# A change to a kernel

A Trainium2 kernel in raw Bass. Each change is traced through the code before it is run; then its result is given, and at the end why.

## The inputs

From the reference program:

~~~python
D_MODEL = 1024
BATCH = 1
SEQ = 512
DEPTH = 2
GRID_W = 64
CTX_LEN = 256
EPS = 1e-6
POOL_WINDOWS = (2, 4, 8, 16)
POOL_GROUPS = len(POOL_WINDOWS)
POOL_GROUP_DIM = D_MODEL // 8
POOL_WIDTH = POOL_GROUPS * POOL_GROUP_DIM
SGU_HEADS = 4
SGU_HEAD_DIM = D_MODEL // 8
SGU_WIDTH = SGU_HEADS * SGU_HEAD_DIM
CHUNK = 128
AB_IN = 2 * POOL_WIDTH + 3 * SGU_WIDTH
AB_MIX = POOL_WIDTH + SGU_WIDTH
FNET_HEADS = 4
FNET_HEAD_DIM = D_MODEL // 8
FNET_WIDTH = FNET_HEADS * FNET_HEAD_DIM
MLA_HEADS = 8
QK_NOPE = 64
QK_ROPE = 32
V_DIM = 64
Q_LORA = D_MODEL // 4
KV_LORA = D_MODEL // 8
MLA_WIDTH = MLA_HEADS * V_DIM
CD_IN = 2 * FNET_WIDTH + Q_LORA + KV_LORA + QK_ROPE + MLA_WIDTH
CD_MIX = FNET_WIDTH + MLA_WIDTH
ROPE_AXIS = QK_ROPE // 2
ROPE_BASE = 10000.0
Q_BLOCK = 128
ALPHA = (2 * DEPTH) ** 0.25
BETA = (8 * DEPTH) ** -0.25
N_EVEN = (DEPTH + 1) // 2
N_ODD = DEPTH // 2
CHUNK_2 = 64
HEAD_DIM = 64
N_HEADS_TOTAL = D_MODEL // HEAD_DIM
N_HEADS_B = N_HEADS_TOTAL // 4
def setup_inputs(seed=0):
    out = dict(first_inputs(seed))
    for name, value in second_inputs(seed + 1).items():
        if name != "x":
            out[name + "_2"] = value
    return out
def setup_inputs(seed=0):
    import zlib
    import numpy as np
    out = dict(_drawn_inputs(seed))
    spreads = {}
    factors = {'ctx': 8.0,
     'c_ctx': 5.279,
     'ab_b_mod': 8.0,
     'ab_pool_scale': 8.0,
     'ab_sgu_b': 8.0,
     'cd_b_mod': 8.0,
     'cd_q_norm': 8.0,
     'cd_kv_norm': 8.0,
     'cd_w_q_up': 6.632,
     'diff_lambda_k1_2': 8.0,
     'rel_bias_2': 2.681}
    for name, (base, spread) in spreads.items():
        noise = np.random.default_rng([zlib.crc32(name.encode()), seed]).standard_normal(out[name].shape)
        drawn = base * np.exp(spread * noise) if base else spread * noise
        out[name] = __import__('jax').numpy.asarray(drawn.astype(out[name].dtype))
    for name, factor in factors.items():
        out[name] = (out[name] * factor).astype(out[name].dtype)
    return out
~~~

## The kernel

This version passes the check below. Parts that the changes do not touch are left out, as marked.

~~~python
from contextlib import ExitStack
import math
import numpy as np
import concourse.bass as bass
from concourse import mybir
F32 = mybir.dt.float32
F32R = mybir.dt.float32r
ACT = mybir.ActivationFunctionType
ALU = mybir.AluOpType
AX = mybir.AxisListType
P = 128
D = 1024
KT = D // P
L = 512
LC = 256
LA = L + LC
NT = L // P
NC = LC // P
BANK = 512
# ... lines 20 to 23 left out
HALO = 8
FF = 2816
FT = FF // P
# ... lines 27 to 30 left out
CW = 256
RANGES = ((0, L), (L, LC))
HALVES = ((0, L // 2), (L // 2, L // 2))
# ... lines 34 to 41 left out
MIX_CHUNKS = [(("A", 0), ((0, P), (384, P))), (("C", 0), ((1920, P), (2304, P))), (("V", 0), ((768, 256),)),
              (("A", 1), ((P, P), (512, P))), (("B", 0), ((1152, P), (1408, P))), (("V", 1), ((1024, P), (2688, P))),
              (("C", 1), ((2048, P), (2432, P))), (("V", 2), ((2816, 256),)), (("V", 3), ((1664, 256),)),
              (("C", 2), ((2176, P), (2560, P))), (("B", 1), ((1280, P), (1536, P))), (("A", 2), ((256, P), (640, P)))]
ROPE_AT, ZERO_AT = (2, 0, 3, 1), (None, 1, 2, 0)
# ... lines 47 to 52 stand in the diff
AB_STEPS = [("turn", 5), ("made", 0, 0, 0), ("made", 0, 1, 0), ("mod", 8), ("v", 6, 4), ("v", 6, 5), ("end", 6), ("split", 7),
            ("group", 0, 0, 1), ("group", 0, 1, 1), ("end", 0), ("split", 1), ("sgu_w",), ("mod", 9)]
# ... lines 55 to 74 left out
    def mark(self, event):
        self.count += self.step
        self.values[event] = self.count
        return self.sem, self.step
# ... lines 79 to 87 left out
class Ring:
    def __init__(self, slots):
        self.slots, self.at = list(slots), 0
    def take(self):
        self.at += 1
        return self.slots[(self.at - 1) % len(self.slots)]
# ... lines 94 to 114 left out
    for layer in range(DEPTH):
# ... lines 116 to 157 left out
MIX_ENGINES = {"chunk": "pe", "project": "pe", "project_v": "pe", "keep": "act", "keep_v": "act", "projected": "pe", "out": "pe", "out_end": "act dve pool", "widen": "pe",
# ... lines 159 to 174 left out
    at = {letter: iter([step for step in steps if engine in MIX_ENGINES[step[0]].split()]) for letter, steps in mix_streams().items()}
    order = [next(at[letter]) for letter in MIX_LETTERS[engine]]
    assert all(next(rest, None) is None for rest in at.values())
    return order
PLAN, CHUNK = weight_plan()
# ... lines 180 to 183 left out
def build(nc, A, out):
    ctx = ExitStack()
    names = [0]
    def sb(scope, name, shape, dt=F32):
        names[0] += 1
        return scope.enter_context(nc.sbuf_tensor(f"{name}_{names[0]}", shape, dt))
    with ctx:
        signals = []
        def signal(name, step=1):
            signals.append(Signal(ctx.enter_context(nc.semaphore(name)), step))
            return signals[-1]
        vecs_landed, ident_landed = signal("vectors_landed", 16), signal("ident_landed", 16)
        x_landed, ctx_landed = [signal(f"x_landed_{i}", 16) for i in range(NT)], signal("ctx_landed", 16)
        raw_landed = [signal(f"raw_landed_{i}", 16) for i in range(2)]
# ... lines 198 to 207 left out
        psum_full = signal("psum_full")
        w_hi_made, silu_c_made, mod_row_made = signal("w_hi_made"), signal("silu_c_made"), signal("mod_row_made")
# ... lines 210 to 215 left out
        silu_made, ff_hi_made, mix_kept = signal("silu_made"), signal("ff_hi_made"), signal("mix_kept")
# ... lines 217 to 221 left out
        cols_made, mod_made, w_lo_made = signal("cols_made"), signal("mod_made"), signal("w_lo_made")
        scale_made, part_made, h_lo_made = signal("one_plus_scale_made"), signal("scaled_by_dve"), signal("h_lo_made")
        sgu_w_turned, diag_made, v_stats = signal("sgu_w_turned"), signal("gate_diag_made"), signal("v_stats_made")
        v_normed, u_gated_made, mixed = signal("v_normed"), signal("u_gated_made"), signal("mixed")
        biased, residual, kept_dve = signal("variance_biased"), signal("residual_step"), signal("latent_kept_by_dve")
# ... lines 227 to 232 stand in the diff
        consts_set, zeroed, pooled = signal("consts_set"), signal("pool_in_zeroed"), signal("pooled")
        rsqrt_made, ln_made, masked, stick_cut = (signal(n) for n in ("rsqrt_made", "ln_made", "band_masked", "stick_masked"))
        bank_of, freed = {}, {}
        psum = ctx.enter_context(nc.psum_tensor("psum", [P, 8 * BANK], F32))
        def bank(b, n=BANK, off=0):
            return psum[:, b * BANK + off:b * BANK + off + n]
        def full(event, n=BANK, off=0):
            return bank(bank_of.get(event, 0), n, off)
        def rows(event, p0, p1, n=BANK, off=0):
# ... lines 242 to 259 stand in the diff
        vec_rows = sb(vec_scope, "vec_rows", [NVEC, P])
        vec_scope.close()
        ctx_parts = ExitStack()
        ctx_hi, ctx_lo = sb(ctx_parts, "ctx_hi", [P, KT, LC], F32R), sb(ctx_parts, "ctx_lo", [P, KT, LC], F32R)
# ... lines 264 to 268 left out
        wide = [sb(ctx, "wide", [P, D]) for _ in range(2)]
        post_g, pre_g = sb(ctx, "post_g", [P, D]), sb(ctx, "pre_g", [P, D])
        first = ExitStack()
# ... lines 272 to 331 left out
        cd.close()
        cd_tail = ExitStack()
        cd_g, cd_b = sb(cd_tail, "g_row", [P, D]), sb(cd_tail, "b_row", [P, D])
# ... lines 335 to 340 stand in the diff
        ffn_scope.close()
        mix, mix_tail = ExitStack(), ExitStack()
# ... lines 343 to 381 left out
            return row.rearrange("p (m r) -> p r m", r=2)
        def tokens(h, k, off, n):
# ... lines 384 to 389 stand in the diff
        slot_of, slot_before, last_in, turns = {}, {}, {}, 0
        for key, c in CHUNK.items():
# ... lines 392 to 397 left out
        def weights(key):
            nk, n = shape_of(CHUNK[key])
# ... lines 400 to 438 left out
        def work_free(event):
# ... lines 440 to 452 left out
                return rope_step[was]
            return h_lo_made[was]
# ... lines 455 to 461 stand in the diff
            def raws_to(end):
                while loaded[0] < min(end + 1, len(PLAN)):
                    c = loaded[0]
                    name, layer, kind, c0, n, _ = PLAN[c]
                    nk, width = shape_of(c)
                    if kind == "rows":
                        src = A[name][layer][c0:c0 + 2 * P, :]
                    elif kind == "pieces":
                        src = A[name][layer][:, c0[-1][0]:c0[-1][0] + c0[-1][1]]
                    else:
                        src = A[name][layer][:, c0:c0 + n]
                    dst = raw[c % 2][:, 0:nk * width].rearrange("p (k n) -> p k n", k=nk)
                    if c > 1:
                        before = key_of[c - 2]
                        if before[0] == "mod":
                            sp.wait_ge(*psum_full["modp", before[1]])
                        else:
                            sp.wait_ge(*w_lo_made[before])
                    if kind == "pieces" and len(c0) == 2:
                        first_piece = A[name][layer][:, c0[0][0]:c0[0][0] + P]
                        sp.dma_start(dst[:, :, 0:P], first_piece.rearrange("(k p) n -> p k n", p=P)).then_inc(*raw_landed[c % 2].mark(("first", c)))
                        dst = dst[:, :, P:CW]
# ... lines 484 to 487 left out
            for name, k in VECS:
                src = A[name]
                while len(src.shape) > 1:
                    src = src.rearrange("a b -> (a b)") if len(src.shape) == 2 else src.rearrange("a b c -> (a b c)")
# ... lines 492 to 500 left out
            def late(m):
                s = m % 3 if m < 12 else 0
                before = m - 1 if m > 12 else m - 3
# ... lines 504 to 606 left out
        def tensor_program(pe):
            holder = {}
            rot = Ring(range(8))
            def claim(b, event):
                if b in holder:
                    pe.wait_ge(*freed.get(holder[b], (psum_full.sem, 1)))
                holder[b] = event
                bank_of[event] = b
                return b
            def done(m, event):
                m.then_inc(*psum_full.mark(event))
            def mm(o, lhsT, rhs, start, stop):
                return pe.matmul(o, lhsT, rhs, start=start, stop=stop, skip_group_check=True)
            def mm3(o, st_hi, st_lo, mv_hi, mv_lo, start, stop):
                mm(o, st_hi, mv_hi, start, False)
                mm(o, st_hi, mv_lo, False, False)
                return mm(o, st_lo, mv_hi, False, stop)
# ... lines 624 to 626 left out
            def end(key):
                psum_full.values["used", key] = psum_full.count
# ... lines 629 to 687 left out
            def down(s, nk, hi, lo, ready, follow):
                chunks = nk // 2
                last = [chunks - TAIL + c for c in range(TAIL)]
                for c in range(chunks - TAIL):
                    begin((s, c))
                    for i in range(NT):
                        m = down_part(s, nk, hi, lo, c, i, i * P, ready, c == 0)
                    done(m, ("chunk", s, c))
                    end((s, c))
                for i in range(NT):
                    order = last if i or chunks == TAIL else [last[0], last[2], last[3], last[1]]
                    for n, c in enumerate(order):
                        if i == 0:
                            pe.wait_ge(*w_lo_made[s, c])
                        m = down_part(s, nk, hi, lo, c, i, i * P, ready, chunks == TAIL and n == 0)
                        if s == "cd" and i == n == 0:
                            attn_turns()
                        if n == TAIL - 1:
                            done(m, ("y", s, i))
                        elif i == NT - 1:
                            done(m, ("tail", s, c))
                        if i == NT - 1:
                            end((s, c))
                    if i and follow:
                        follow(i - 1)
                rot.at = 0
# ... lines 714 to 1038 left out
            def cd_ready(i, k, h):
                if k < 4:
                    if i == 0 and h == 0:
                        pe.wait_ge(*h_lo_made["fnet", k])
                elif k == 4 and h == 0:
                    pe.wait_ge(*h_lo_made["attn", i])
            down("cd", KT, h_hi, h_lo, cd_ready, lambda i: rms_turn("cd", i))
            def first_groups(s, groups, to):
                for half_ in range(2):
                    pe.wait_ge(*h_lo_made["rt", s, 2 * half_ + 1, 1])
                    for n, (event, key, j) in enumerate(groups):
                        w = begin(key) if half_ == 0 and j == 0 else weights(key)
                        project((*event, half_), w, j * P, P, h_hi, h_lo, *HALVES[half_], rot)
                        if half_ == 0 and n == 2:
                            rms_turn(s, 3)
                        if half_ == 1 and n == 1:
                            end(groups[0][1])
                end(groups[3][1])
            def ffn(f, layer, before, more):
# ... lines 1058 to 1069 stand in the diff
                down(s, FT, *ff, ready, (lambda i: rms_turn(s, i)) if more else None)
            def mixing(layer, before):
                s = ("mix", layer)
# ... lines 1073 to 1087 left out
                def out_ready(i, k, h):
                    if h == 0 and k in (0, 3):
                        pe.wait_ge(*h_lo_made["ot", s, i, k // 3])
# ... lines 1091 to 1232 left out
        def scalar_program(act):
# ... lines 1234 to 1253 left out
            def split_at(c):
                if c < len(PLAN) and PLAN[c][5]:
                    split_hi(key_of[c])
# ... lines 1257 to 1303 left out
            def turn_square(s, t):
                act.wait_ge(*(ln_put[t] if s == "cd" else residual["x", s, t]))
                if t:
                    act.wait_ge(*psum_full["rt", s, t - 1, 1])
                act.activation(wide[1][:, :], X[:, t, :], ACT.Square, scale=D ** -0.5,
                               accum_out=stat("turn", t, 0, 1)).then_inc(*squared.mark(("turn", s, t)))
            def turn_hi(s, t):
                for h in range(2):
                    event = ("rt", s, t, h)
                    act.wait_ge(*psum_full[event])
                    act.activation(main_hi[:, 4 * h:4 * h + 4, t * P:(t + 1) * P], full(event).rearrange("p (k n) -> p k n", k=4),
                                   ACT.Copy).then_inc(*h_hi_made.mark(event))
            def residual_square(s, t):
                event = ("y", s, t)
                if t:
                    act.wait_ge(*residual["x", s, t - 1])
# ... lines 1320 to 1331 stand in the diff
                    if i == NT - 1 and s != "cd":
                        split_at(first_chunk + chunks)
                        split_at(first_chunk + chunks + 1)
                    if s != "cd":
                        sink(i)
                    if more and i:
                        turn_hi(s, i - 1)
                    if s == "cd" and i == NT - 2:
                        split_at(first_chunk + chunks)
                    if more and i < NT - 1:
                        turn_square(s, i)
                    if s == "cd" and i == NT - 2:
                        split_at(first_chunk + chunks + 1)
# ... lines 1345 to 1518 left out
            def first_groups(before, sinks, split_after):
                for half_ in range(2):
                    for n, sink in enumerate(sinks):
                        sink(half_)
                        if half_ == 0 and n == 0:
                            turn_square(before, 3)
                        if half_ == 0 and n == 1:
                            turn_hi(before, 3)
                        if half_ == 1 and n == 1:
                            split_at(split_after)
            def ffn(f, layer, before, more):
                s = ("ffn", f, layer)
                used = []
                def gate(k, half_, n):
# ... lines 1533 to 1560 stand in the diff
                    dst, scale = feature[c0]
                    event = ("feature", s, c0, half_)
                    copy(dst[:, off:off + n], event, full(event, n), mix_kept, (s, c0), scale=scale)
                sinks = [lambda half_, c0=c0: put(c0, half_, *HALVES[half_]) for c in range(2) for c0, _ in MIX_CHUNKS[c][1]]
# ... lines 1565 to 1668 left out
        def vector_program(dve):
# ... lines 1670 to 1676 left out
            def split_at(c):
                if c < len(PLAN) and PLAN[c][5]:
                    split_lo(key_of[c])
# ... lines 1680 to 1693 left out
            dve.tensor_tensor(mod_sum[:, :], ident[:, 0:2], ident[:, 32:34], ALU.add).then_inc(*mod_sum_made.mark("first"))
# ... lines 1695 to 1742 left out
                    dve.tensor_tensor(w[:, :], y[:, sl], grow[:, sl], ALU.mult).then_inc(*residual.mark(("gated", s, t, h)))
# ... lines 1744 to 1775 left out
            def turn_lo(s, t):
                for h in range(2):
                    event = ("rt", s, t, h)
                    ks, at = slice(4 * h, 4 * h + 4), slice(t * P, (t + 1) * P)
                    split_lo_of(event, main_lo[:, ks, at], full(event).rearrange("p (k n) -> p k n", k=4), main_hi[:, ks, at])
                    freed[event] = h_lo_made[event]
            def residual_add(s, t):
                event, y, w = ("y", s, t), psum[:, 2 * t * BANK:(2 * t + 2) * BANK], wide[0]
                if t == 0:
                    dve.wait_ge(*post_g_landed[s])
                dve.wait_ge(*rsqrt_made[event])
                dve.scalar_tensor_tensor(out=w[:, :], in0=y, scalar=stat("rms", t, 2, 3), in1=post_g[:, :], op0=ALU.mult,
                                         op1=ALU.mult).then_inc(*residual.mark(("normed", s, t)))
                for h in range(2):
# ... lines 1790 to 1801 stand in the diff
                    if s == "cd":
                        sink(i)
                    if more and i:
                        turn_lo(s, i - 1)
                    if s != "cd":
                        sink(i)
                    elif i == NT - 2:
                        split_at(first_chunk + chunks)
                    if more and i < NT - 1:
                        turn_scale(s, i)
                    if i == NT - 2:
                        if s != "cd":
                            split_at(first_chunk + chunks)
                        split_at(first_chunk + chunks + 1)
            def features(p):
# ... lines 1817 to 1819 left out
                dve.tensor_scalar(scale1[:, 2 * p:2 * p + 2, :], mod_ab[:, 8 + 2 * p:10 + 2 * p, :], 1.0, None, ALU.add).then_inc(*scale_made.mark(("ab", p)))
# ... lines 1821 to 1837 left out
            def v_norms(t):
                heads = [4 * t + hd for hd in range(4)]
                places = [full(("v", 6 + hd // 2, t), P, hd % 2 * P + v_place(6 + hd // 2, t)) for hd in range(4)]
# ... lines 1841 to 2054 left out
            for n in range(len(seq) + 2):
# ... lines 2056 to 2066 left out
                if 0 <= n - 1 < len(seq):
# ... lines 2068 to 2072 left out
                    dve.tensor_copy(probsT[(n - 1) % 2][:, BANK:LA], full(event, LA - BANK)).then_inc(*turned_dve.mark(("mla", hd, t)))
# ... lines 2074 to 2087 left out
            for t in range(NT):
# ... lines 2089 to 2092 left out
                dve.tensor_tensor(wv, full(event).rearrange("p (k n) -> p k n", k=4), silu_dg[:, :, t * P:(t + 1) * P],
                                  ALU.mult).then_inc(*part_made.mark(event))
# ... lines 2095 to 2101 stand in the diff
                        if half_ == 0 and n == 1:
                            turn_scale(before, 3)
# ... lines 2104 to 2109 stand in the diff
                def up(k, half_, off, n):
                    event, w = ("up", s, k, half_), work[len(used) % 3][:, 0:n]
# ... lines 2112 to 2130 stand in the diff
                first_groups(before, [lambda half_: None] * 4, CHUNK["mix_in", layer, 2])
                def lambda_sums():
                    dve.wait_ge(*lam_landed[layer])
                    for i in range(2):
                        dve.tensor_tensor(lam[:, 2 * i, :], lam[:, 2 * i, :], lam[:, 2 * i + 1, :], ALU.mult).then_inc(*lam_made.mark((s, i)))
                        dve.wait_ge(*lam_made[s, i])
                        dve.tensor_reduce(lam_s[:, i:i + 1], lam[:, 2 * i, :], AX.X, ALU.add).then_inc(*lam_made.mark(("sums", s)))
                def minus_lambda():
                    dve.wait_ge(*lam_exp[s])
                    dve.tensor_tensor(lam_s[:, 4:5], lam_s[:, 2:3], lam_s[:, 3:4], ALU.subtract).then_inc(*lam_made.mark(("difference", s)))
                    dve.wait_ge(*lam_made["difference", s])
                    dve.tensor_scalar(lam_s[:, 5:6], lam_s[:, 4:5], -1.0, -lam_init, ALU.mult, ALU.add).then_inc(*lam_made.mark(s))
# ... lines 2143 to 2265 left out
                        dve.tensor_tensor(ov, ov, sub_g[:, :].unsqueeze(1).broadcast_to([P, 4, 64]), ALU.mult).then_inc(*ob_step.mark(("done", s, t)))
# ... lines 2267 to 2282 left out
        def gpsimd_program(pool):
# ... lines 2284 to 2293 left out
            for g, window in enumerate(POOL_WINDOWS):
# ... lines 2295 to 2299 left out
                while span < window:
# ... lines 2301 to 2304 left out
                    src, side, span = dst, 1 - side, 2 * span
# ... lines 2306 to 2333 left out
            def mean_rsqrt(event, kind, t, weight=1.0):
                pool.wait_ge(*squared[event])
                pool.tensor_scalar(stat(kind, t, 1, 2), stat(kind, t, 0, 1), 1.0 / weight ** 2, EPS / weight ** 2, ALU.mult,
                                   ALU.add).then_inc(*pool_biased.mark(event))
                pool.wait_ge(*pool_biased[event])
                pool.tensor_tensor(stat(kind, t, 2, 3), stat(kind, t, 1, 2), half[:, 0:1], ALU.pow).then_inc(*rsqrt_made.mark(event))
# ... lines 2340 to 2343 left out
            for layer in range(DEPTH):
                for s in (("ffn", 1, layer), ("mix", layer), ("ffn", 2, layer)):
                    before = {"mix": ("ffn", 1, layer)}.get(s[0])
# ... lines 2347 to 2352 stand in the diff
                        for step in MIX_ORDER["pool"]:
                            if step[0] == "stick_mask":
# ... lines 2355 to 2359 left out
                                for kt in range(NT):
                                    o = STARTS[kt]
                                    pool.tensor_tensor(soft[:, o:o + P], soft[:, o:o + P], strict[:, 0, :], ALU.mult)
                                    pool.tensor_tensor(z[:, o:o + P], z[:, o:o + P], strict[:, 1, :], ALU.add).then_inc(*stick_cut.mark((s, h)))
# ... lines 2364 to 2380 left out
        block = ctx.enter_context(nc.Block())
# ... lines 2382 to 2422 left out
def kernel(**inputs):
# ... lines 2424 to 2433 left out
    A = {n: nc.dram_tensor(f"in_{n}", a.shape, mybir.dt.from_np(a.dtype), kind="ExternalInput").ap()
# ... lines 2435 to 2439 left out
~~~

## The check

Each version is built for the chip and then run in the instruction-level simulator with its race detector on. The run must end, and the outputs must be finite and agree with the reference within bounds. A version can fail by a data race, a semaphore race, a deadlock, NaN or inf, wrong values, a read of memory that it has not written, or a refusal by the build. The simulator fills memory that was never written with NaN and refuses most reads of bytes that still belong to an earlier tile.

## Change 1, to the kernel above

~~~diff
--- before.py
+++ after.py
@@ -47,6 +47,9 @@
 CD_PIECES = {n: divmod(i, 4) for i, n in enumerate((4, 6, 7, 8, 10, 12, 14, 15, 21, 22, 23, 24, 26, 27, 28, 30))}
 LATE_MOD = [("ab_w_mod", c0) for c0 in range(2 * D, 3 * D, CW)] + [("cd_w_mod", c0) for c0 in range(0, 3 * D, CW)]
 TAIL = 4
+FAST_FROM = 2
+FAST_ORDER = ((1, "A11", "a"), (6, "S2", "b"), (5, "S1", "c"), (7, "S3", "b"), (2, "A12", "a"), (3, "S4", "c"), (4, "A22", "b"))
+FAST_PLACE = {"A11": 0, "A12": 1, "A22": 2, "S1": 3, "S2": 4, "S3": 5, "S4": 6}
 STARTS = {0: 0, 1: 512, 3: 896, 2: 1024}
 SW = 1280
 MOD_FIRST = (0, 4, 1, 5, 2, 6, 3, 7)
@@ -227,6 +230,7 @@
         rope_step, maxed, turned_dve = signal("rope_step"), signal("row_max_made"), signal("probs_turned_by_dve")
         summed, gated, ff_lo_made = signal("reciprocal_made"), signal("up_gated"), signal("ff_lo_made")
         stick_dve = signal("stick_step_dve")
+        fast_summed, fast_kept, fast_mixed, fast_t = signal("fast_summed"), signal("fast_product_kept"), signal("fast_weights_mixed"), signal("fast_tokens_mixed")
         attn_put, lam_made, weighed = signal("attention_put"), signal("lambda_made"), signal("maps_weighed")
         biased_in, ob_step = signal("scores_biased"), signal("subln_step")
         pool_biased = signal("mean_biased_by_pool")
@@ -242,18 +246,27 @@
             b = bank_of.get(event, 0)
             return psum[p0:p1, b * BANK + off:b * BANK + off + n]
         raw = [sb(ctx, "raw", [P, 2048]) for _ in range(2)]
+        plain_scope = ExitStack()
+        w_plain = [[sb(plain_scope, "w_plain", [P, 2048]) for _ in range(2)][1] for _ in range(2)]
+        plain_scope.close()
         w_split = [(sb(ctx, "w_hi", [P, 2048], F32R), sb(ctx, "w_lo", [P, 2048], F32R)) for _ in range(2)]
         X = sb(ctx, "X", [P, NT, D])
         probs_scope = ExitStack()
         sb(probs_scope, "first_blocks", [P, 4, L])
         probs = [sb(probs_scope, "probs", [P, LA]) for _ in range(2)]
         probs_scope.close()
+        plain_scope = ExitStack()
+        main_plain = [sb(plain_scope, "h_plain", [P, KT, L]) for _ in range(2)][1]
+        plain_scope.close()
         main_hi = sb(ctx, "h_hi", [P, KT, L], F32R)
         main_lo = sb(ctx, "h_lo", [P, KT, L], F32R)
         cols = sb(ctx, "cols", [P, NVEC])
         ident = sb(ctx, "ident", [P, P])
         ones = sb(ctx, "ones", [P, P])
         half = sb(ctx, "minus_half", [P, 8])
+        rounded_scope = ExitStack()
+        work_rounded = [sb(rounded_scope, "work_rounded", [P, BANK], F32R) for _ in range(2)]
+        rounded_scope.close()
         work = [sb(ctx, "work", [P, BANK]) for _ in range(3)]
         stats = sb(ctx, "stats", [P, 32])
         vec_scope = ExitStack()
@@ -335,6 +348,9 @@
         cd_spare = [(sb(cd_tail, "spare_hi", [P, 2048], F32R), sb(cd_tail, "spare_lo", [P, 2048], F32R)) for _ in range(2)]
         cd_tail.close()
         first.close()
+        plain_scope = ExitStack()
+        hi_plain, ff_plain = (sb(plain_scope, n, [P, FT, L]) for n in ("ff_room", "ff_plain"))
+        plain_scope.close()
         ffn_scope = ExitStack()
         ff_hi = sb(ffn_scope, "ff_hi", [P, FT, L], F32R)
         ff_lo = sb(ffn_scope, "ff_lo", [P, FT, L], F32R)
@@ -384,6 +400,33 @@
             return h[0][:, k, off:off + n] if off < L else h[1][:, k, off - L:off - L + n]
         h_hi, h_lo = (main_hi, ctx_hi), (main_lo, ctx_lo)
         ff = ((ff_hi, None), (ff_lo, None))
+        quarter = CW
+        t_hi, t_lo, t_plain = [t[:, 8 * i:8 * i + 8, :].rearrange("p a b -> p (a b)").rearrange("p (t k n) -> p t k n", t=4, k=4)
+                               for t, i in ((ff_hi, 0), (ff_hi, 1), (hi_plain, 1))]
+        fast_room, fast_room_plain = [t[:, 16:22, :].rearrange("p a b -> p (a b)") for t in (ff_hi, hi_plain)]
+        def fast_weights(key, name):
+            n = FAST_PLACE[name]
+            if n < 4:
+                parts = [t[:, n * L:(n + 1) * L] for t in (*w_split[slot_of[key]], w_plain[slot_of[key]])]
+            elif key[0] == "gate":
+                parts = [t[:, (n - 4 + 3 * lo) * L:(n - 3 + 3 * lo) * L] for t, lo in ((fast_room, 0), (fast_room, 1), (fast_room_plain, 1))]
+            elif n < 6:
+                return [t[:, 0:4, quarter + (n - 4) * P:quarter + (n - 3) * P] for t in (main_hi, main_lo, main_plain)]
+            else:
+                parts = [t[:, :] for t in (*work_rounded, work[1])]
+            return [t.rearrange("p (k n) -> p k n", k=4) for t in parts]
+        def fast_block(key, k_half, tile):
+            return raw[CHUNK[key] % 2][:, :].rearrange("p (k n) -> p k n", k=KT)[:, 4 * k_half:4 * k_half + 4, tile * P:(tile + 1) * P]
+        def fast_tokens(product, k):
+            if product < 4:
+                k, half_ = {1: (k, 0), 2: (4 + k, 0), 3: (4 + k, 1)}[product]
+                return [t[:, k, half_ * quarter:(half_ + 1) * quarter] for t in (main_hi, main_lo)]
+            return [t[:, {5: 0, 6: 1, 7: 2, 4: 3}[product], k, :] for t in (t_hi, t_lo)]
+        def fast_stage(q, name):
+            i = ("67", "6", "1", "5").index(name)
+            return wide[q % 2][:, i * quarter:(i + 1) * quarter]
+        def fast_keys(f, layer):
+            return [(kind, f, layer, c) for c in range(FAST_FROM, FF // CW) for kind in ("gate", "up")]
         def shape_of(c):
             _, _, kind, _, n, _ = PLAN[c]
             return (2, D) if kind == "rows" else (4 if kind == "fnet" else KT, n)
@@ -455,7 +498,7 @@
         def y_bank(s, t):
             return 4 if (s, t) == ("ab_c", 1) else 2 * t
         def ff_ready(s, k):
-            return ff_lo_made["up", s, k, int(k < 2)]
+            return ff_lo_made["ff", s, k // 2]
         key_of = {c: key for key, c in CHUNK.items()}
         def sync_program(sp):
             loaded = [0]
@@ -1058,12 +1101,40 @@
                 s = ("ffn", f, layer)
                 first_groups(before, [(("gate", s, j), ("gate", f, layer, 0), j) for j in range(2)] +
                              [(("up", s, j), ("up", f, layer, 0), j) for j in range(2)], s)
-                for c in range(1, FF // CW):
+                for c in range(1, FAST_FROM):
                     for kind in ("gate", "up"):
                         w = begin((kind, f, layer, c))
                         for j in range(2):
                             project((kind, s, 2 * c + j, 0), w, j * P, P, h_hi, h_lo, 0, L, rot)
                         end((kind, f, layer, c))
+                rot.at = 2
+                for q, key in enumerate(fast_keys(f, layer)):
+                    banks = {}
+                    for product, name, to in FAST_ORDER:
+                        opens = to not in banks
+                        if opens:
+                            banks[to] = claim(rot.take(), ("fast", s, q, to))
+                        if product == 1:
+                            pe.wait_ge(*w_lo_made[key, "A1"])
+                        elif product == 6:
+                            pe.wait_ge(*w_lo_made[key, "S2"])
+                            if q == 0:
+                                pe.wait_ge(*fast_t["lo", s])
+                        elif product == 7:
+                            pe.wait_ge(*fast_kept[s, q, "6"])
+                            pe.wait_ge(*w_lo_made[key, "S3"])
+                        elif product == 2:
+                            pe.wait_ge(*fast_kept[s, q, "1"])
+                        elif product == 3:
+                            pe.wait_ge(*fast_kept[s, q, "5"])
+                            pe.wait_ge(*w_lo_made[key])
+                        elif product == 4:
+                            pe.wait_ge(*fast_kept[s, q, "67"])
+                        w = fast_weights(key, name)
+                        for k in range(4):
+                            m = mm3(bank(banks[to], quarter), w[0][:, k, :], w[1][:, k, :], *fast_tokens(product, k), opens and k == 0, False)
+                        done(m, ("fast", s, q, product))
+                    end(key)
                 def ready(i, k, h):
                     if i == 0 and h == 0:
                         pe.wait_ge(*ff_ready(s, k))
@@ -1320,12 +1391,16 @@
                 act.wait_ge(*psum_full[event])
                 act.activation(wide[0][:, :], psum[:, 2 * t * BANK:(2 * t + 2) * BANK], ACT.Square, scale=D ** -0.5,
                                accum_out=stat("rms", t, 0, 1)).then_inc(*squared.mark(event))
-            def down(s, nk, sink, more=True):
+            def down(s, nk, sink, more=True, split_ff=None):
                 first_chunk, chunks = CHUNK[s, 0], nk // 2
                 for c in range(chunks - TAIL):
                     if c:
                         split_at(first_chunk + c + 1)
+                    if split_ff:
+                        split_ff(c + 2)
                 for n in range(1, TAIL):
+                    if split_ff and n < 3:
+                        split_ff(chunks - 3 + n)
                     if s != "cd":
                         split_at(first_chunk + chunks - TAIL + n)
                 for i in range(NT):
@@ -1533,28 +1608,81 @@
                     event, u = ("gate", s, k, half_), len(used)
                     used.append((k, half_))
                     if u > 2:
-                        act.wait_ge(*ff_lo_made["up", s, *used[u - 3]])
+                        act.wait_ge(*gated["up", s, *used[u - 3]])
                     elif before == "cd":
                         act.wait_ge(*residual[max((e for e in work_order if work_number[e] % 3 == u), key=work_number.get)])
                     copy(work[u % 3][:, 0:n], event, full(event, n), silu_made, func=ACT.Silu)
-                def up(k, half_, off, n):
-                    event = ("up", s, k, half_)
-                    act.wait_ge(*gated[event])
-                    act.activation(ff_hi[:, k, off:off + n], work[used.index((k, half_)) % 3][:, 0:n], ACT.Copy).then_inc(*ff_hi_made.mark(event))
-                sinks = [lambda half_, j=j: gate(j, half_, LC) for j in range(2)]
-                sinks += [lambda half_, j=j: up(j, half_, *HALVES[half_]) for j in range(2)]
+                keys = fast_keys(f, layer)
+                def hi_blocks(key, name):
+                    if name == "A1":
+                        act.wait_ge(*raw_landed[CHUNK[key] % 2][CHUNK[key]])
+                        act.wait_ge(*psum_full["used", slot_before[key]])
+                        dst = w_split[slot_of[key]][0][:, 0:2 * L].rearrange("p (k n) -> p k n", k=KT)
+                        src = raw[CHUNK[key] % 2][:, :].rearrange("p (k n) -> p k n", k=KT)[:, :, 0:P]
+                    else:
+                        dst, src = fast_weights(key, "A22")[0], fast_block(key, 1, 1)
+                    act.activation(dst, src, ACT.Copy).then_inc(*w_hi_made.mark((key, name)))
+                def hi_mixed(key, name):
+                    act.wait_ge(*fast_mixed[key, name])
+                    dst, _, src = fast_weights(key, name)
+                    act.activation(dst, src, ACT.Copy).then_inc(*w_hi_made.mark((key, name)))
+                def keep(q, product, to, name):
+                    act.wait_ge(*psum_full["fast", s, q, product])
+                    b = bank_of.get(("fast", s, q, to), 0)
+                    act.activation(fast_stage(q, name), bank(b, quarter), ACT.Copy).then_inc(*fast_kept.mark((s, q, name)))
+                def ff_rounded(c):
+                    act.wait_ge(*psum_full["fast", s, len(keys) - 1, 7 if c < 3 else 4])
+                    act.wait_ge(*(fast_summed[s, 2 * (c - FAST_FROM) + 1, "end"] if c >= FAST_FROM else gated["up", s, 2 * c + 1, int(c == 0)]))
+                    act.activation(ff_hi[:, 2 * c:2 * c + 2, :], ff_plain[:, 2 * c:2 * c + 2, :], ACT.Copy).then_inc(*ff_hi_made.mark(("ff", s, c)))
+                sinks = [lambda half_, j=j: gate(j, half_, LC) for j in range(2)] + [lambda half_: None] * 2
                 first_groups(before, sinks, CHUNK["gate", f, layer, 1])
-                for c in range(1, FF // CW):
+                for c in range(1, FAST_FROM):
                     split_at(CHUNK["up", f, layer, c])
                     for j in range(2):
                         gate(2 * c + j, 0, L)
-                    split_at(CHUNK["up", f, layer, c] + 1)
-                    for j in range(2):
-                        up(2 * c + j, 0, 0, L)
+                act.wait_ge(*fast_t["mixed", s])
+                for i in range(4):
+                    act.activation(t_hi[:, i, :, :], t_plain[:, i, :, :], ACT.Copy).then_inc(*fast_t.mark(("hi", s, i)))
+                for name in ("A1", "A22"):
+                    hi_blocks(keys[0], name)
+                for name in ("S1", "S2", "S3", "S4"):
+                    hi_mixed(keys[0], name)
+                for q, key in enumerate(keys):
+                    following = keys[q + 1] if q + 1 < len(keys) else None
+                    k = 2 * key[3]
+                    if following:
+                        hi_blocks(following, "A1")
+                    else:
+                        split_at(CHUNK[s, 0])
+                    if q > 1:
+                        act.wait_ge(*fast_summed[s, q - 2, "end"])
+                    keep(q, 1, "a", "1")
+                    if following:
+                        hi_blocks(following, "A22")
+                    keep(q, 6, "b", "6")
+                    if key[0] == "up":
+                        act.wait_ge(*fast_summed[s, q - 1, "end"])
+                        rest = ff_plain[:, k:k + 2, :].rearrange("p a b -> p (a b)")[:, quarter:]
+                        act.activation(rest, rest, ACT.Silu).then_inc(*silu_made.mark(("fast", s, q - 1, "rest")))
+                    keep(q, 5, "c", "5")
+                    if following:
+                        hi_mixed(following, "S1")
+                        hi_mixed(following, "S2")
+                    keep(q, 7, "b", "67")
+                    if following:
+                        hi_mixed(following, "S3")
+                        hi_mixed(following, "S4")
+                    if key[0] == "gate":
+                        act.wait_ge(*psum_full["fast", s, q, 2])
+                        act.activation(ff_plain[:, k, 0:quarter], full(("fast", s, q, "a"), quarter), ACT.Silu).then_inc(
+                            *silu_made.mark(("fast", s, q, "first")))
+                        freed["fast", s, q, "a"] = silu_made["fast", s, q, "first"]
+                ff_rounded(0)
+                ff_rounded(1)
                 split_at(CHUNK[s, 1])
                 if f == 1:
                     act.preload_act_table_set("natural_log_exp_and_others")
-                down(s, FT, lambda i: residual_square(s, i), more)
+                down(s, FT, lambda i: residual_square(s, i), more, ff_rounded)
             def mixing(layer, before):
                 s = ("mix", layer)
                 def put(c0, half_, off, n):
@@ -1790,12 +1918,16 @@
                     freed["y", s, t, h] = residual["normed", s, t]
                 dve.wait_ge(*residual["normed", s, t])
                 dve.tensor_tensor(X[:, t, :], X[:, t, :], w[:, :], ALU.add).then_inc(*residual.mark(("x", s, t)))
-            def down(s, nk, sink, more=True):
+            def down(s, nk, sink, more=True, split_ff=None):
                 first_chunk, chunks = CHUNK[s, 0], nk // 2
                 for c in range(chunks - TAIL):
                     if c:
                         split_at(first_chunk + c + 1)
+                    if split_ff:
+                        split_ff(c + 2)
                 for n in range(1, TAIL):
+                    if split_ff and n < 3:
+                        split_ff(chunks - 3 + n)
                     if s != "cd":
                         split_at(first_chunk + chunks - TAIL + n)
                 for i in range(NT):
@@ -2095,7 +2227,7 @@
                 freed[event] = part_made[event]
                 split_lo_of(event, main_lo[:, 4:8, t * P:(t + 1) * P], wv, main_hi[:, 4:8, t * P:(t + 1) * P])
             down("cd", KT, lambda i: layer_norm("cd", i, X[:, i, :], gate_rows[:, 0, :], cd_g))
-            def first_groups(before, sinks, split_after):
+            def first_groups(before, sinks, split_after, then=None):
                 for half_ in range(2):
                     for n, sink in enumerate(sinks):
                         sink(half_)
@@ -2104,6 +2236,8 @@
                             turn_lo(before, 3)
                         if half_ == 1 and n == 1:
                             split_at(split_after)
+                            if then:
+                                then()
             def ffn(f, layer, before, more):
                 s = ("ffn", f, layer)
                 used = []
@@ -2112,19 +2246,115 @@
                     used.append((k, half_))
                     dve.wait_ge(*silu_made["gate", s, k, half_])
                     dve.wait_ge(*psum_full[event])
-                    dve.tensor_tensor(w, w, full(event, n), ALU.mult).then_inc(*gated.mark(event))
+                    dve.tensor_tensor(ff_plain[:, k, off:off + n], w, full(event, n), ALU.mult).then_inc(*gated.mark(event))
                     freed[event] = gated[event]
-                    dve.wait_ge(*ff_hi_made[event])
-                    dve.tensor_tensor(ff_lo[:, k, off:off + n], w, ff_hi[:, k, off:off + n].bitcast(F32), ALU.subtract).then_inc(*ff_lo_made.mark(event))
+                keys = fast_keys(f, layer)
+                def mix_tokens():
+                    def block(k_half, half_):
+                        return [t[:, 4 * k_half:4 * k_half + 4, half_ * quarter:(half_ + 1) * quarter].bitcast(F32) for t in (main_hi, main_lo)]
+                    t1, t2, t3, t4 = [t_plain[:, i, :, :] for i in range(4)]
+                    b11, b21 = [wide[i][:, :].rearrange("p (k n) -> p k n", k=4) for i in range(2)]
+                    dve.wait_ge(*h_lo_made["rt", before, NT - 1, 1])
+                    for dst, b in ((t1, block(0, 1)), (b11, block(0, 0)), (t3, block(1, 1)), (b21, block(1, 0))):
+                        m = dve.tensor_tensor(dst, b[0], b[1], ALU.add)
+                    m.then_inc(*fast_t.mark(("plain", s)))
+                    dve.wait_ge(*fast_t["plain", s])
+                    dve.tensor_tensor(t3, t3, t1, ALU.subtract).then_inc(*fast_t.mark(("T3", s)))
+                    dve.wait_ge(*fast_t["T3", s])
+                    dve.tensor_tensor(t1, t1, b11, ALU.subtract)
+                    dve.tensor_tensor(t2, t3, b11, ALU.add).then_inc(*fast_t.mark(("T2", s)))
+                    dve.wait_ge(*fast_t["T2", s])
+                    dve.tensor_tensor(t4, b21, t2, ALU.subtract).then_inc(*fast_t.mark(("mixed", s)))
+                def lo_blocks(key, name):
+                    dve.wait_ge(*w_hi_made[key, name])
+                    if name == "A1":
+                        dst, hi = [w_split[slot_of[key]][j][:, 0:2 * L].rearrange("p (k n) -> p k n", k=KT) for j in (1, 0)]
+                        src = raw[CHUNK[key] % 2][:, :].rearrange("p (k n) -> p k n", k=KT)[:, :, 0:P]
+                    else:
+                        hi, dst, _ = fast_weights(key, "A22")
+                        src = fast_block(key, 1, 1)
+                    dve.tensor_tensor(dst, src, hi.bitcast(F32), ALU.subtract).then_inc(*w_lo_made.mark((key, name)))
+                def lo_mixed(key, name):
+                    dve.wait_ge(*w_hi_made[key, name])
+                    if name in ("S1", "S2"):
+                        dve.wait_ge(*fast_mixed[key, "S2" if name == "S1" else "S4"])
+                    hi, lo, plain = fast_weights(key, name)
+                    dve.tensor_tensor(lo, plain, hi.bitcast(F32), ALU.subtract).then_inc(*w_lo_made.mark(key if name == "S4" else (key, name)))
+                def half_sums(q):
+                    dve.wait_ge(*fast_kept[s, q, "5"])
+                    for name in ("6", "5"):
+                        dve.tensor_tensor(fast_stage(q, name), fast_stage(q, name), fast_stage(q, "1"), ALU.add).then_inc(
+                            *fast_summed.mark((s, q, "half", name)))
+                def places(q):
+                    k = 2 * keys[q][3]
+                    if keys[q][0] == "gate":
+                        return ff_plain[:, k, quarter:L], ff_plain[:, k + 1, 0:quarter], ff_plain[:, k + 1, quarter:L]
+                    return fast_stage(q, "6"), fast_stage(q, "1"), fast_stage(q, "5")
+                def first_block(q):
+                    dve.wait_ge(*psum_full["fast", s, q, 3])
+                    dve.wait_ge(*fast_summed[s, q, "half", "5"])
+                    dve.tensor_tensor(places(q)[0], fast_stage(q, "6"), full(("fast", s, q, "c"), quarter), ALU.add).then_inc(*fast_summed.mark((s, q, "12")))
+                    freed["fast", s, q, "c"] = fast_summed[s, q, "12"]
+                def last_blocks(q):
+                    k = 2 * keys[q][3]
+                    gates = keys[q][0] == "gate"
+                    dve.wait_ge(*fast_kept[s, q, "67"])
+                    dve.tensor_tensor(places(q)[2], fast_stage(q, "5"), fast_stage(q, "67"), ALU.add).then_inc(*fast_summed.mark((s, q, "22")))
+                    if not gates:
+                        event = ("fast", s, q, "a")
+                        dve.wait_ge(*silu_made["fast", s, q - 1, "first"])
+                        dve.wait_ge(*psum_full["fast", s, q, 2])
+                        dve.tensor_tensor(ff_plain[:, k, 0:quarter], ff_plain[:, k, 0:quarter], full(event, quarter), ALU.mult).then_inc(
+                            *fast_summed.mark((s, q, "11")))
+                        freed[event] = fast_summed[s, q, "11"]
+                    event = ("fast", s, q, "b")
+                    dve.wait_ge(*psum_full["fast", s, q, 4])
+                    dve.tensor_tensor(places(q)[1], fast_stage(q, "1"), full(event, quarter), ALU.add).then_inc(
+                        *fast_summed.mark((s, q, "end" if gates else "21")))
+                    freed[event] = fast_summed[s, q, "end" if gates else "21"]
+                    if not gates:
+                        rest = ff_plain[:, k:k + 2, :].rearrange("p a b -> p (a b)")[:, quarter:]
+                        dve.wait_ge(*silu_made["fast", s, q - 1, "rest"])
+                        dve.wait_ge(*fast_summed[s, q, "21"])
+                        dve.tensor_tensor(rest, rest, wide[q % 2][:, quarter:], ALU.mult).then_inc(*fast_summed.mark((s, q, "end")))
+                def ff_rest(c):
+                    dve.wait_ge(*ff_hi_made["ff", s, c])
+                    at = slice(2 * c, 2 * c + 2)
+                    dve.tensor_tensor(ff_lo[:, at, :], ff_plain[:, at, :], ff_hi[:, at, :].bitcast(F32), ALU.subtract).then_inc(*ff_lo_made.mark(("ff", s, c)))
                 sinks = [lambda half_: None] * 2 + [lambda half_, j=j: up(j, half_, *HALVES[half_]) for j in range(2)]
-                first_groups(before, sinks, CHUNK["gate", f, layer, 1])
-                for c in range(1, FF // CW):
+                first_groups(before, sinks, CHUNK["gate", f, layer, 1], mix_tokens)
+                for c in range(1, FAST_FROM):
                     split_at(CHUNK["up", f, layer, c])
-                    split_at(CHUNK["up", f, layer, c] + 1)
+                for i in range(4):
+                    dve.wait_ge(*fast_t["hi", s, i])
+                    m = dve.tensor_tensor(t_lo[:, i, :, :], t_plain[:, i, :, :], t_hi[:, i, :, :].bitcast(F32), ALU.subtract)
+                m.then_inc(*fast_t.mark(("lo", s)))
+                for name in ("A1", "A22"):
+                    lo_blocks(keys[0], name)
+                for name in ("S1", "S2", "S3", "S4"):
+                    lo_mixed(keys[0], name)
+                for c in range(1, FAST_FROM):
                     for j in range(2):
                         up(2 * c + j, 0, 0, L)
+                for q, key in enumerate(keys):
+                    following = keys[q + 1] if q + 1 < len(keys) else None
+                    if q:
+                        last_blocks(q - 1)
+                    if following:
+                        lo_blocks(following, "A1")
+                        lo_blocks(following, "A22")
+                    else:
+                        split_at(CHUNK[s, 0])
+                    half_sums(q)
+                    if following:
+                        for name in ("S1", "S2", "S3", "S4"):
+                            lo_mixed(following, name)
+                    first_block(q)
+                ff_rest(0)
+                last_blocks(len(keys) - 1)
+                ff_rest(1)
                 split_at(CHUNK[s, 1])
-                down(s, FT, lambda i: residual_add(s, i), more)
+                down(s, FT, lambda i: residual_add(s, i), more, ff_rest)
             def mixing(layer, before):
                 s = ("mix", layer)
                 lam_init = 0.8 - 0.6 * math.exp(-0.3 * layer)
@@ -2347,6 +2577,19 @@
                     if s[0] == "ffn":
                         before = ("mix", layer) if s[1] == 2 else ("cd" if layer == 0 else ("ffn", 2, layer - 1))
                     mean_rsqrt(("turn", before, 3), "turn", 3)
+                    if s[0] == "ffn":
+                        for q, key in enumerate(fast_keys(s[1], layer)):
+                            mixed_ = {name: fast_weights(key, name)[2] for name in ("S1", "S2", "S3", "S4")}
+                            pool.wait_ge(*raw_landed[CHUNK[key] % 2][CHUNK[key]])
+                            pool.wait_ge(*psum_full["used", slot_before[key]])
+                            if q == 0:
+                                pool.wait_ge(*fast_t["mixed", s])
+                            pool.tensor_tensor(mixed_["S1"], fast_block(key, 0, 1), fast_block(key, 1, 1), ALU.add).then_inc(*fast_mixed.mark((key, "S1")))
+                            pool.wait_ge(*fast_mixed[key, "S1"])
+                            pool.tensor_tensor(mixed_["S2"], mixed_["S1"], fast_block(key, 0, 0), ALU.subtract).then_inc(*fast_mixed.mark((key, "S2")))
+                            pool.tensor_tensor(mixed_["S3"], fast_block(key, 0, 0), fast_block(key, 0, 1), ALU.subtract).then_inc(*fast_mixed.mark((key, "S3")))
+                            pool.wait_ge(*fast_mixed[key, "S2"])
+                            pool.tensor_tensor(mixed_["S4"], fast_block(key, 1, 0), mixed_["S2"], ALU.subtract).then_inc(*fast_mixed.mark((key, "S4")))
                     if s[0] == "mix":
                         pool.wait_ge(*band_landed[layer])
                         pool.memset(band_bias[0:64, :, 192:256], NEG).then_inc(*masked.mark(s))
~~~

### Trace

1. Hunks in order.
 - Constants: `FAST_FROM` = 2, seven products into banks a, b, c, and a weight place for each of seven operands.
 - Four new semaphores.
 - Aliases: `w_plain` over `w_lo`, `main_plain` over `main_lo`, `work_rounded` over `work[0]` and `work[1]`, `hi_plain`/`ff_plain` over `ff_hi`/`ff_lo`.
 - Helpers: views of `t_hi`, `t_lo`, `fast_room`, and stages in `wide`.
 - `ff_ready` takes a new key.
 - PE: chunk 1 stays plain; chunks 2..10 give 18 keys q = 0..17 of seven products.
 - Act: rounding, keeps, Silu, `ff_rounded`. DVE: token mixing, lows, sums, `ff_rest`.
 - Pool: S1..S4 per key.

2. Does the algebra hold? `mix_tokens` gives t3 = B22-B12, t1 = B12-B11, t2 = t3+B11, t4 = B21-t2. Pool gives S1 = A21+A22, S2 = S1-A11, S3 = A11-A21, S4 = A12-S2. Bank a holds P1+P2, c holds P5+P3, and b holds P6, then +P7, then +P4 with t4's sign turned. The sums are a; (6+1)+c; 1+b; (5+1)+67. These are Winograd's four blocks, placed at [k,0:256], [k,256:512], [k+1,0:256], [k+1,256:512]. For "up", stages 1..3 of `wide` lie in that same order.

3. Do the aliases fall where claimed? Four `w_plain` tensors are laid down and the second and fourth kept; `w_split` then lays hi, lo, hi, lo, so the kept ones are the lows. `main_plain` is the second of two, `main_lo`. `ff_plain` is the second of its scope, `ff_lo`. Sizes match, so no space grows.

4. PSUM. From `rot.at = 2`, q=0 takes banks 2,3,4; q=1 takes 5,6,7; q=2 takes 0,1,2. `claim` waits for the old holder's `freed`. Reopening bank b for product 7 waits `fast_kept[s, q, "6"]`, product 2 waits "1", product 3 waits "5", product 4 waits "67". Only the first matmul of a bank has start set, which fits the Trainium skill's statement that a matmul without `first_mm` adds where the written bit is set. Bank a of a gate key is freed by the Silu, after Act's own keep; b and c are freed by DVE ops that waited for the keeps.

5. Stages: could Act overwrite `wide[q % 2]` too early? `act.wait_ge(*fast_summed[s, q - 2, "end"])` guards q = 2..17. For q = 0, `mix_tokens` reads both `wide` tiles, and Act has already waited `fast_t["mixed", s]`.

6. Lows written over plains. S1's low overwrites what Pool reads for S2: `lo_mixed` waits `fast_mixed[key, "S2"]`. S2's low waits "S4". The raw buffer is reloaded after `w_lo_made[key]`, marked at S4, whose chain goes through Pool's last read. Product 6 waits S2's low, marked after S1's, so product 5 is covered.

7. Deadlock at the ends? For q=17, DVE runs `ff_rest(0)` before `last_blocks(17)`. It needs Act's `ff_rounded(0)`, which needs product 7 of q=17, which needs only "6" kept and S3's low. No cycle. `split_ff` in `down` covers c = 2..8 and then 9, 10.

8. Return of `ff_hi`. Tiles 0..5 hold T1..T3 highs, read by products 5, 6, 7; `ff_rounded` waits product 7 for c<3, and product 4 otherwise. Tiles 16..21 are gate-weight room, finished by then.

9. Now `work` as weight room. For an "up" key, `fast_weights(key, "S4")` reaches `parts = [t[:, :] for t in (*work_rounded, work[1])]`, so Pool writes S4 into all of `work[1]`. First such key: q=1, ("up", f, layer, 2). Is `work[1]` idle then?

10. Uses of `work` by the plain chunks: Act's `used` runs (0,0), (1,0), (0,1), (1,1), (2,0), (3,0), u = 0..5, slots 0,1,2,0,1,2. So `gate(2, 0, L)` has u=4: `copy(work[u % 3][:, 0:n], ...)` writes all of `work[1]`, and DVE's `up(2,0,0,L)` reads it in `dve.tensor_tensor(ff_plain[:, k, off:off + n], w, full(event, n), ALU.mult)`.

11. DVE runs `up(2)` late: after the T lows and after `lo_mixed(keys[0], ...)` for S1..S4, the last waiting on Pool's q=0 S4 through Act. So when Pool finishes q=0, `up(2)` is still ahead on DVE, while Pool goes straight on to q=1.

12. Which waits does Pool meet at q=1?
 - `raw_landed[CHUNK[key] % 2][CHUNK[key]]`: the load of up 2 was issued after `w_lo_made` of two chunks before, up 1. DVE marks that in `split_at(CHUNK["up", f, layer, c])`, before `up(2)`.
 - `psum_full["used", slot_before[key]]`: the slot rule is left out; with two split slots it is up 1, which PE marks after its matmuls for tiles 2 and 3. PE's claims there wait for earlier holders, not for `gated["up", s, 2, 0]`.
 - `fast_t["mixed", s]` was waited at q=0 only; it comes from `mix_tokens` inside `first_groups`, earlier still.
 - Then only Pool's own `fast_mixed`.
None follows Act's write of `work[1]` at u=4 or DVE's read of it.

13. Could the reverse order hold, the gate copy after the S4 write? Act's copy waits `gated["up", s, *used[1]]`, nothing from Pool. DVE's `up(2)` follows Pool's q=0 S4 but not q=1's. So the pair is unordered both ways: Pool writes `work[1]` while DVE may still read the Silu values. The engines run independently unless a semaphore joins them, as the Trainium skill's architecture page states. In time Pool's three preceding 512-element ops may let DVE win, but no wait secures it.

14. Do later "up" keys suffer? q=3 waits "used" of q=1's key, after PE's S4 reads, and the plain chunks are past by then. `main_plain` at q=1 is covered: mixing is waited at q=0, and PE's plain reads end with up 1. `fast_room` waits for the mixing too. `work[0]` is written by Act's `hi_mixed`, reached after keeps that depend on lows DVE made after `up(1,·)`. The hole is `work[1]` at q=1, in each feed-forward.

15. Weighing: algebra, banks, stages and end order close. The one open place is Pool's first S4 into `work[1]` against Act's copy and DVE's product of tile 2. Nothing printed orders them, and the race detector should meet this in the first feed-forward, before any value is compared. The remaining doubt is the unprinted load order and slot rule. The forecast is a data race.

Verdict before the run: it fails with a data race (chance of passing: 19 in 100).

### Result

The version deadlocked.

~~~text
DeadlockException: Deadlock detected!
simulate(): machine quiescent with 13 timeline(s) still parked — deadlock:
  Core 0: DVE waits for ACT, ACT waits for DVE.
  Core 0: DVE is stuck at I-24363 (TensorTensor, kernel.py:2262): fast_tokens_mixed (Sem194) is 1 and must be >= 17. ACT I-19822 (Activation, kernel.py:1645) would add 1, but comes 2 instructions after I-19819, where ACT is stuck; 34 more instructions would add to it.
  Core 0: ACT is stuck at I-19819 (EventSemaphore, just before kernel.py:1337): up_gated (Sem188) is 2 and must be >= 3. DVE I-24371 (TensorTensor, kernel.py:2249) would add 1, but comes 5 instructions after I-24363, where DVE is stuck; 21 more instructions would add to it.
~~~

## Trying a fix

DVE has added the 1 for `("plain", s)` and then asks `fast_tokens_mixed` (Sem194) for 17. `mark` numbers increments in tracing order, yet `fast_t` is marked by two engines. Act marks `("hi", s, i)` four times in each of four feed-forwards, 16 marks, likely traced first; DVE's first mark becomes 17. Act cannot supply them: `gate(3, 0, L)` waits for `up_gated` (Sem188) 3, the product of `up(0, 1)`, which DVE runs after `mix_tokens`. The `("hi", s, i)` line sets this off. Each counter needs one engine; `ff_hi_made`, marked by Act at every printed place, can carry these events without a new semaphore. Steps 9 to 13 name a separate hole: Pool's first `S4` in `work[1]` needs the product of tile 2.

~~~diff
--- before.py
+++ after.py
@@ -1643,5 +1643,5 @@
                 act.wait_ge(*fast_t["mixed", s])
                 for i in range(4):
-                    act.activation(t_hi[:, i, :, :], t_plain[:, i, :, :], ACT.Copy).then_inc(*fast_t.mark(("hi", s, i)))
+                    act.activation(t_hi[:, i, :, :], t_plain[:, i, :, :], ACT.Copy).then_inc(*ff_hi_made.mark(("tokens", s, i)))
                 for name in ("A1", "A22"):
                     hi_blocks(keys[0], name)
@@ -2327,5 +2327,5 @@
                     split_at(CHUNK["up", f, layer, c])
                 for i in range(4):
-                    dve.wait_ge(*fast_t["hi", s, i])
+                    dve.wait_ge(*ff_hi_made["tokens", s, i])
                     m = dve.tensor_tensor(t_lo[:, i, :, :], t_plain[:, i, :, :], t_hi[:, i, :, :].bitcast(F32), ALU.subtract)
                 m.then_inc(*fast_t.mark(("lo", s)))
@@ -2585,4 +2585,6 @@
                             if q == 0:
                                 pool.wait_ge(*fast_t["mixed", s])
+                            if q == 1:
+                                pool.wait_ge(*gated["up", s, 2 * FAST_FROM - 2, 0])
                             pool.tensor_tensor(mixed_["S1"], fast_block(key, 0, 1), fast_block(key, 1, 1), ALU.add).then_inc(*fast_mixed.mark((key, "S1")))
                             pool.wait_ge(*fast_mixed[key, "S1"])
~~~

With `fast_t` marked by DVE alone, `plain` of the first feed-forward is 1 and `mixed` is 4, so DVE and Act pass. Pool's new wait at q=1 orders its write of `work[1]` behind both Act's copy and DVE's read; `up(2)` needs only Pool's q=0 results, so no cycle arises. The risk lies in left-out lines: loads or slot rules that leaned on the old feed-forward order, and faults the early stop hid. Passing is the likelier outcome. Chance of passing: 72 in 100.

The patched version passed the check.

The run confirms that the waits can now be met; nothing was run on a chip. The deadlock is cured. Pool's added wait was not tested alone, and the race it targets was never shown. It stands before `S1`, though only `S4` writes `work[1]`, so it also holds `S1` to `S3`, which do not need it; by the printed lines it could stand before `S4`, which was not run. "Each counter needs one engine" is too strong: two engines may share a counter where their marks are numbered in the order in which the waits force them to happen. The lines that set the tracing order are left out, but the threshold of 17 in the message fits Act's 16 marks being numbered first.

## Why change 1 failed

The rule is in the code: `mark` does `self.count += self.step` and stores the running count as the event's threshold, whichever engine marks. Before the change, Act marked `ff_hi_made` and DVE marked `ff_lo_made` in the feed-forward, so each count followed one program. A chip would hang as well, since the increments cannot reach the threshold; the Trainium skill's page on hangs lists unsatisfiable semaphore waits as a cause. That was not run on a chip.

The trace in hindsight. Step 1 listed "Four new semaphores" without asking which engines mark each. Step 7 asked about deadlock only "at the ends", and no step worked out a `fast_t` threshold. Steps 5, 12 and 14 took the token mixing as done, step 12 saying it comes "earlier still"; in the failing run `fast_t["mixed", s]` never fires. Even tracing DVE first fails: its 20 marks would give Act's first `hi` 21, while at most 4 + 4 increments precede DVE's wait for it.

Step 13's pair on `work[1]` is unordered by the printed lines, but the failing run stopped before it, so no run showed that race. The patched version waits for `gated["up", s, 2 * FAST_FROM - 2, 0]`, DVE's product of tile 2, which itself follows Act's copy, so the pair is ordered there. Step 15 wrongly called this the one open place and expected the detector to meet it in the first feed-forward, where a certain deadlock comes first.

To carry over. When a change adds a semaphore whose thresholds are a running count taken at trace time, list every engine that marks it and compute the first threshold over all layers. Two engines marking one such count, each traced whole, can make a first wait unreachable.
